# A change to a kernel

A Trainium2 kernel in raw Bass. Each change is traced through the code before it is run; then its result is given, and at the end why.

## The inputs

From the reference program:

~~~python
D_MODEL = 2048
BATCH = 1
SEQ = 256
DEPTH = 2
N_A = DEPTH // 2
N_B = DEPTH - N_A
EXPAND = 2
D_INNER = EXPAND * D_MODEL
SSM_HEAD_DIM = 64
N_SSM_HEADS = D_INNER // SSM_HEAD_DIM
D_STATE = 128
N_GROUPS = 8
HEADS_PER_GROUP = N_SSM_HEADS // N_GROUPS
CONV_W = 4
CONV_DIM = D_INNER + 2 * N_GROUPS * D_STATE
IN_DIM = D_INNER + CONV_DIM + N_SSM_HEADS
CHUNK = 128
DIFF_HEAD_DIM = 64
N_DIFF_HEADS = D_MODEL // (2 * DIFF_HEAD_DIM)
Q_BLOCK = 128
NUM_BUCKETS = 32
MAX_DISTANCE = 128
D_FF = 4 * D_MODEL
NORM_EPS = 1e-6
kernel_name = "yoco_mamba2_diffattn_block"
~~~

The reference program's inputs, by name, type and shape:

~~~text
x: float32 [1, 256, 2048]
a_in_proj: float32 [1, 2048, 10304]
a_conv_w: float32 [1, 4, 6144]
a_conv_b: float32 [1, 6144]
a_dt_bias: float32 [1, 64]
a_A_log: float32 [1, 64]
a_D: float32 [1, 64]
a_gate_norm_w: float32 [1, 4096]
a_out_proj: float32 [1, 4096, 2048]
kv_norm_w: float32 [2048]
w_k: float32 [2048, 2048]
w_v: float32 [2048, 2048]
rel_bias: float32 [32, 16]
b_w_q: float32 [1, 2048, 2048]
b_lambda_q1: float32 [1, 64]
b_lambda_k1: float32 [1, 64]
b_lambda_q2: float32 [1, 64]
b_lambda_k2: float32 [1, 64]
b_subln_w: float32 [1, 128]
b_out_proj: float32 [1, 2048, 2048]
norm_pre_mix: float32 [2, 2048]
norm_post_mix: float32 [2, 2048]
norm_pre_mlp: float32 [2, 2048]
norm_post_mlp: float32 [2, 2048]
mlp_w1: float32 [2, 2048, 8192]
mlp_w2: float32 [2, 8192, 2048]
~~~

## The kernel

This version passes the check below. Parts that the changes do not touch are left out, as marked.

~~~python
from contextlib import ExitStack
import numpy as np
import concourse.bass as bass
from concourse import mybir
F32 = mybir.dt.float32
F32R = mybir.dt.float32r
I32 = mybir.dt.int32
BF16 = mybir.dt.bfloat16
ALU = mybir.AluOpType
ACT = mybir.ActivationFunctionType
AX = mybir.AxisListType.X
P = 128
D = 2048
S = 256
MT = S // P
DI = 2 * D
G = 8
R = 8
PD = 64
NS = 128
NH = G * R
TAPS = 4
# ... lines 23 to 27 left out
HG = 4
# ... lines 29 to 31 left out
BLK = 512
KT = D // P
NT = D // BLK
PIECES = 4
BUCKETS = 32
MAX_DISTANCE = 128
LAMBDA_INIT = 0.8 - 0.6 * float(np.exp(-0.3))
MASKED = -1.0e30
# ... lines 40 to 52 stand in the diff
def bucket_bounds():
    exact = BUCKETS // 2
# ... lines 55 to 71 left out
        self.raw, self.split = n % RING, n % LEAD
        self.used = number + 1
        self.arrived = 16 * (n // RING + 1)
class Phase:
    def __init__(self, slabs, blocks, before, per_block=1):
        self.slabs, self.blocks, self.per_block, self.next = slabs, blocks, per_block, None
        self.first = self.block0 = self.ready0 = 0
# ... lines 79 to 83 left out
    def slab(self, k, t=0, per=0):
        if per == 0 and k >= self.slabs:
            return self.next.slab(k - self.slabs) if self.next else None
        assert per % LEAD == 0 and per % RING == 0
        n = self.first + k
        slab = Slab(n, n + t * per)
        slab.arrived += t * (16 * per // RING)
# ... lines 91 to 96 stand in the diff
    return isinstance(g, int) and g == blocks - 1
class Tally:
    def __init__(self, engine, sem):
        self.engine, self.sem, self.base, self.k, self.at = engine, sem, 0, 0, 0
    def mark(self, ins):
        ins.then_inc(self.sem, 1)
        self.k += 1
    def wait(self, back=0):
        self.engine.wait_ge(self.sem, self.at + self.k - back)
# ... lines 106 to 114 left out
def piece(n):
    return slice(n * D // PIECES, (n + 1) * D // PIECES)
def build(nc, w, out):
    mix = Phase(1 + 20 + 7 * 28 + 8, G, None)
    mlp0 = Phase(8 + 7 * 32 + 24, FF // BLK, mix)
    att = Phase(4 * 24 + 4 * 8, QG, mlp0, per_block=HG)
    mlp1 = Phase(8 + 7 * 32 + 24, FF // BLK, att)
    in_proj, out_proj = w["a_in_proj"][0], w["a_out_proj"][0]
# ... lines 123 to 129 stand in the diff
    MLP_FIRST = units(("up", 8), ("next", 8))
# ... lines 131 to 147 left out
    with ctx:
        def sb(name, shape, dt=F32, stack=ctx):
            return stack.enter_context(nc.sbuf_tensor(name, shape, dt))
        rooms = {}
        def halves(name, shape, phase, stack=ctx):
            n = shape[1] * shape[2]
            room = stack.enter_context(nc.sbuf_tensor(name, [P, 2 * n + phase // 4], F32R, align_bytes=UNIT))
            rooms[name] = room
            return [room[:, phase // 4 + i * n:phase // 4 + (i + 1) * n].rearrange("p (k n) -> p k n", k=shape[1])
                    for i in range(2)]
        def features_in(room, start):
            return [room[:, start + i * 4 * S:start + (i + 1) * 4 * S].rearrange("p (f s) -> p f s", f=4) for i in range(2)]
        def sem(name):
            return ctx.enter_context(nc.semaphore(name))
# ... lines 162 to 168 stand in the diff
        junk = sb("junk", [P, 2 * MT, BLK], BF16)
        ident = sb("ident", [P, P])
        ones = sb("ones", [P, P])
        rs_row = sb("rs_row", [P, S])
# ... lines 173 to 176 left out
        ssy, ssh = part[:, :, 0:NT], part[:, :, NT:]
        stat = sb("stat", [P, 22])
        sum_y, sum_h, rsy, rsh, ssg, rsg, rsa, rs_x, rs_h, rs_a, rs_k = (
            stat[:, 2 * i:2 * i + 2] for i in range(11))
        neglam = sb("neglam", [P, 4])
        rs_q = sb("rs_q", [P, MT])
        ps = ctx.enter_context(nc.psum_tensor("ps", [P, 8, BLK], F32))
        mem = ExitStack()
        def mb(name, shape, dt=F32):
            return sb(name, shape, dt, mem)
        par_rows = mb("par_rows", [P, 4, P])
# ... lines 188 to 190 left out
        pre = mb("pre", [P, 6, TAPS - 1 + S])
        conv = mb("conv", [P, 6, S])
        xs = mb("xs", [P, MT, BLK])
# ... lines 194 to 196 left out
        zs = mb("zs", [P, 4, S])
# ... lines 198 to 205 left out
        hd = mb("hd", [P, 3, NH])
# ... lines 207 to 212 left out
        dcol = mb("dcol", [P, NH // 2])
        cumt = mb("cumt", [NH, S])
        cpar = mb("cpar", [P, TAPS + 1, 6])
# ... lines 216 to 240 left out
        cum_dram = nc.dram_tensor("cum_scratch", [NH, S], F32, kind="Internal").ap()
        bias_dram = nc.dram_tensor("bias_scratch", [HEADS, P + S], F32, kind="Internal").ap()
# ... lines 243 to 249 stand in the diff
            sem("postw_in"), sem("cum_out"), sem("cumb_in"), sem("bias_out"), sem("tab_in"))
        y_zeroed, acc_added, half_added = sem("y_zeroed"), sem("acc_added"), sem("half_added")
        y_sq, yw_ready, h_new, h_sq, rms_ready = sem("y_sq"), sem("yw_ready"), sem("h_new"), sem("h_sq"), sem("rms_ready")
        rows_cleared = sem("rows_cleared")
        xt_done, x_hi, x_lo = sem("xt_done"), sem("x_hi"), sem("x_lo")
        b_hi, h_ready, u_ready = sem("b_hi"), sem("h_ready"), sem("u_ready")
        xk_hi, xk_lo, rs_spread, rs_row_ready = sem("xk_hi"), sem("xk_lo"), sem("rs_spread"), sem("rs_row_ready")
        dve_chain, act_chain, pool_chain = sem("dve_chain"), sem("act_chain"), sem("pool_chain")
        dt_rows = sem("dt_rows")
# ... lines 259 to 265 stand in the diff
            sem("spread_done"), sem("xs_ready"), sem("pool_ready"), sem("cb_ready"), sem("mt_ready"))
        state_done, state_ready, y_done, zs_ready = (
            sem("state_done"), sem("state_ready"), sem("y_done"), sem("zs_ready"))
        gated, g_sq, g_added, g_summed, sums_read, ecb_ready = (
            sem("gated"), sem("g_sq"), sem("g_added"), sem("g_summed"), sem("sums_read"), sem("ecb_ready"))
# ... lines 271 to 274 left out
        lam_ready, lam_e, subw_ready = sem("lam_ready"), sem("lam_e"), sem("subw_ready")
# ... lines 276 to 278 left out
        def _(sp):
# ... lines 280 to 288 left out
            def mix_load(s, unit, i, g):
                if unit == "dt":
                    load(s, in_proj[:, DT0:DT0 + NH], 16)
                elif unit == "xs":
                    load(s, tile(in_proj, 256 * i, 256, XBC0 + g * BLK, BLK), 2)
                elif unit == "bc":
                    load(s, tile(in_proj, 1024 * (i % 2), 1024, (B0, C0)[i // 2] + g * NS, NS), 8)
                elif unit == "z":
# ... lines 297 to 323 stand in the diff
            for k, (unit, i) in enumerate(MIX_LAST):
# ... lines 325 to 363 left out
        def _(pool):
# ... lines 365 to 370 left out
            chain.wait()
            g_.affine_select(out=ident[:, :], in_=ident[:, :], compare_op=ALU.not_equal, fill=1.0, base=0,
# ... lines 373 to 387 stand in the diff
            for b in range(BUCKETS):
                lo, hi = P + bounds[b], P + bounds[b + 1]
# ... lines 390 to 393 left out
            def zero_y(r):
                pool.wait_ge(x_lo, KT // 2 * (r + 1))
                for nt in range(NT):
                    last = g_.memset(y[:, :, nt * BLK:(nt + 1) * BLK], 0.0)
                last.then_inc(y_zeroed, 1)
# ... lines 399 to 406 left out
            def group(g):
# ... lines 408 to 442 left out
                g_.tensor_tensor(out=yg[:, :, :], in0=conv[:, 0:4, :], in1=column_bcast(dcol[:, bass.ds(g * 4, 4)], S),
                                 op=ALU.mult).then_inc(pool_ready, 1)
# ... lines 445 to 450 stand in the diff
            chain.leave(G - 1, 4)
# ... lines 452 to 468 left out
        @block.scalar
# ... lines 470 to 480 stand in the diff
                for n in ns:
                    t, p = n // PIECES, n % PIECES
                    if n >= 2 * MT:
                        act.wait_ge(h_sq, MT * PIECES * r + n + 1 - 2 * MT)
                    square_sum(n % (2 * MT), h[:, t, piece(p)], ssh[:, t, p:p + 1], h_sq)
            def x_half(i, bank, dst, col, done):
# ... lines 487 to 490 left out
                last.then_inc(done, 1)
            def x_halves(r, tiles, col):
                for i in tiles:
# ... lines 494 to 501 stand in the diff
                        if (nt, t) == (NT - 1, 0):
                            act.wait_ge(half_added, r + 1)
                        else:
                            act.wait_ge(acc_added, NT * (ph.block0 + ph.blocks - 1) + nt + 1)
                        square_sum(MT * (nt % 2) + t, y[:, t, nt * BLK:(nt + 1) * BLK], ssy[:, t, nt:nt + 1], y_sq)
            def block_hi(dst):
                for f in range(4):
                    last = sc.activation(dst[:, f, :], yg[:, f, :], ACT.Copy, scale=gpar[:, f:f + 1])
# ... lines 510 to 559 stand in the diff
                    last.then_inc(silu_done, 1)
                if (unit, i) == SILU_BC[z_first]:
                    act.wait_ge(conv_done, 2 * g + 2)
# ... lines 563 to 578 left out
                if (unit, i) == STATE[z_first]:
# ... lines 580 to 597 stand in the diff
                    body(unit, i)
# ... lines 599 to 611 left out
                def first_step(unit, i):
                    if unit == "up" and i < 3:
                        x_halves(r, range(2 * i + 2, 2 * i + 4), col)
                    if unit == "up" and i in (3, 4):
                        act.wait_ge(h_new, H_STEPS * r)
                        square_sums(r, range(4 * (i - 3), 4 * (i - 2)))
                    if (unit, i) == RS_USED:
                        spread_rs(r)
                        up(0, 0)
                    if (unit, i) == ("next", 7):
                        up(1, 1)
# ... lines 623 to 681 left out
        @block.vector
# ... lines 683 to 691 stand in the diff
                chain.wait()
# ... lines 693 to 714 left out
            def diagonal(rs, done):
                for t in range(MT):
                    ve.tensor_scalar(diag[:, t, :], ident[:, :], rs[:, t:t + 1], None, ALU.mult).then_inc(done, 1)
            def steps(ph, first_k, order, body, t=0, per=0, urgent=False, early=None):
                for k, (unit, i) in enumerate(order):
                    ahead = ph.slab(first_k + k + LEAD, t, per)
                    if early:
                        early(unit, i)
                    if urgent and k == len(order) - 1:
                        dve.wait_ge(slab_used, ph.slab(first_k + k).used)
# ... lines 725 to 731 stand in the diff
                    body(unit, i)
# ... lines 733 to 745 left out
            def inverse_rms_of_h(r):
                dve.wait_ge(h_sq, MT * PIECES * (r + 1))
                link(ve.reduce_sum(sum_h, ssh, AX))
                inverse_rms(rsh, sum_h, D, 1e-6)
# ... lines 750 to 756 left out
            def x_halves(r, tiles, col):
                for i in tiles:
                    dve.wait_ge(x_hi, KT // 2 * r + i + 1)
                    x_half(i, TURN_BANKS[i], xhi, xlo, col, x_lo)
# ... lines 761 to 807 left out
            def gate_factor(g):
                dve.wait_ge(g_summed, g)
                ve.tensor_copy(ssg, ps[:, 7, 0:MT]).then_inc(sums_read, 1)
# ... lines 811 to 821 stand in the diff
                    link(ve.tensor_tensor(out=lamv[:, 2 * i, :], in0=lamv[:, 2 * i, :], in1=lamv[:, 2 * i + 1, :], op=ALU.mult))
                    last = ve.reduce_sum(neglam[:, i:i + 1], lamv[:, 2 * i, :], AX)
                last.then_inc(lam_ready, 1)
# ... lines 825 to 837 stand in the diff
                link(ve.tensor_scalar(tmp[:, 0, :, :], tmp[:, 2, :, :], 1.0, None, ALU.is_equal))
# ... lines 839 to 845 left out
                link(ve.tensor_tensor(out=dt[:, :, :], in0=dt[:, :, :], in1=tmp[:, 3, :, :], op=ALU.add))
# ... lines 847 to 884 stand in the diff
                    first_step(unit, i)
# ... lines 886 to 891 left out
                if (unit, i) == (("z", 1) if z_first else ("xs", 4)):
                    dve.wait_ge(cumb_in, 16 * (g + 1))
                    dve.wait_ge(gcum_ready, g + 1)
                    if not first:
                        dve.wait_ge(y_done, g)
                    for c in range(MT):
                        for r in range(R):
# ... lines 899 to 927 stand in the diff
                    dve.wait_ge(spread_done, 2 * g + 2)
# ... lines 929 to 932 left out
                if (unit, i) == INTRA[z_first]:
                    dve.wait_ge(cb_ready, g + 1)
                    for c in range(MT):
                        dve.wait_ge(decay_done, 2 * g + c + 1)
                        ve.tensor_tensor(out=m[:, c, :, :], in0=m[:, c, :, :],
# ... lines 938 to 944 stand in the diff
                    by_bank = yg[:, :, :].rearrange("p (b f) s -> p b (f s)", b=2)
# ... lines 946 to 949 left out
                    chain.wait()
# ... lines 951 to 957 stand in the diff
                steps(mix, 21, MIX_BODY, lambda u, i: mix_step(False, t + 1, u, i), t, 28)
# ... lines 959 to 963 left out
            def mlp(ph, r, col):
# ... lines 965 to 980 left out
                def first_step(unit, i):
                    if unit == "up" and i < 3:
                        x_halves(r, range(2 * i + 2, 2 * i + 4), col)
                    if (unit, i) == ("up", 5):
                        inverse_rms_of_h(r)
                        diagonal(rsh, rms_ready)
# ... lines 987 to 993 stand in the diff
                def step(unit, i, b):
# ... lines 995 to 1051 left out
            def att_step(first, g, unit, i):
# ... lines 1053 to 1062 left out
                if unit in "qk" and not first:
# ... lines 1064 to 1070 stand in the diff
                    attend(i - 8, g)
                if unit in OUT_BLOCK:
                    if (unit, i) == ("out0", 0):
                        dve.wait_ge(y_zeroed, 3)
# ... lines 1075 to 1085 left out
        def _(pe):
            te = nc.tensor
            def three(outs, lhs, rhs, start, stop):
                (lh, ll), (rh, rl) = lhs, rhs
# ... lines 1090 to 1097 stand in the diff
                for f in range(cols // P):
                    for j in range(tiles):
                        k = i * tiles + j
                        dst = ps[:, banks[f // 2], (f % 2 + half) * S:(f % 2 + half + 1) * S]
                        c = slice(f * P, (f + 1) * P)
# ... lines 1103 to 1111 stand in the diff
                        c = slice(t * P, (t + 1) * P)
                        if cols == BLK:
                            dst, start = ps[:, bank + t, :], k == 0
                        else:
                            dst, start = ps[:, bank, t * cols:(t + 1) * cols], k == 0 and t == 0
                        last = three(dst, (x[0][:, k, c], x[1][:, k, c]), (wh[:, j, :], wl[:, j, :]),
                                     start=start, stop=(i == slabs - 1 and j == tiles - 1))
                last.then_inc(slab_used, 1)
# ... lines 1120 to 1131 left out
            def output(ph, s, i, b, block, banks=OUT_BANKS):
                nt = i // 2
                if i == 0:
                    pe.wait_ge(h_ready, ph.features(b))
                a = 4 * (ph.block0 + b) + nt
# ... lines 1137 to 1147 stand in the diff
                        pe.wait_ge(xk_lo, i - 5)
                for j in range(2):
                    for t in range(MT):
                        k = 2 * i + j
                        last = te.transpose(ps[:, TURN_BANKS[i], j * S + t * P:j * S + (t + 1) * P], h[:, t, k * P:(k + 1) * P],
                                            ident[:, :])
                last.then_inc(xt_done, 1)
            def keep_awake(times=AWAKE, bank=TURN_BANKS[4]):
                for n in range(times):
                    te.transpose(ps[:, bank, (n % 4) * P:(n % 4 + 1) * P], ident[:, :], ident[:, :])
            def spread_rs(r, bank):
                pe.wait_ge(rms_ready, MT * (r + 1))
                for t in range(MT):
                    last = te.matmul(ps[:, bank, t * P:(t + 1) * P], ones[:, :], diag[:, t, :], start=True, stop=True,
                                     skip_group_check=True)
# ... lines 1163 to 1171 stand in the diff
                    last = te.transpose(ps[:, 2, i * P:(i + 1) * P], par_rows[:, i, :], ident[:, :])
                last.then_inc(par_t, 1)
            def spread(g):
                pe.wait_ge(silu_done, 2 * g + 2)
# ... lines 1176 to 1185 left out
            def mix_step(first, g, unit, i, s):
# ... lines 1187 to 1200 left out
                    feature_major(s, i, (3, 4), x)
# ... lines 1202 to 1208 stand in the diff
                            pe.wait_ge(acc_added, 4 * (G - 2) + 1)
                    else:
                        if i == 4:
                            pe.wait_ge(pre_ready, 3 * g + 2)
# ... lines 1213 to 1215 left out
                if (unit, i) == ("xs", 5) and not first:
# ... lines 1217 to 1228 stand in the diff
                    for c in range(MT):
# ... lines 1230 to 1262 left out
            def sum_squares(g):
                pe.wait_ge(g_added, g)
                for c in range(MT):
                    last = te.matmul(ps[:, 7, c:c + 1], zs[:, 0, c * P:(c + 1) * P], ones[:, 0:1], start=True, stop=True,
# ... lines 1267 to 1286 stand in the diff
            for k, (unit, i) in enumerate(MIX_LAST):
# ... lines 1288 to 1357 left out
            def att_step(first, g, unit, i, s):
                if unit == "q":
                    feature_major(s, i, (0, 1), x)
                if unit == "k":
                    feature_major(s, i, (3, 4), xk)
# ... lines 1363 to 1369 stand in the diff
                            pe.wait_ge(h_ready, att.features(g - 1))
# ... lines 1371 to 1417 left out
~~~

## The check

Each version is built for the chip and then run in the instruction-level simulator with its race detector on. The run must end, and the outputs must be finite and agree with the reference within bounds. A version can fail by a data race, a semaphore race, a deadlock, NaN or inf, wrong values, a read of memory that it has not written, or a refusal by the build. The simulator fills memory that was never written with NaN and refuses most reads of bytes that still belong to an earlier tile.

## Change 1, to the kernel above

~~~diff
--- before.py
+++ after.py
@@ -40,13 +40,14 @@
 LEAD = 4
 SLAB = 1024
 SMALL_LOADS = 9
-X_PIECE = (0, 1, 2, 2, 3, 3, 4, 4)
 RING = 4
 UNIT = 512
-X_PHASE, KV_PHASE, B_PHASE = 32, 0, (0, 0)
+X_PHASE, KV_PHASE, B_PHASE = 32, 32, (0, 0)
+SLOT = SLAB + UNIT // 4
+SHIFT = {"v": KV_PHASE // 4}
 TURN_BANKS = (3, 4, 5, 6, 2, 7, 3, 4)
 H_PIECES = ((0, 256), (256, 512), (512, 1024), (1024, 1536), (1536, 2048))
-AWAKE = 40
+AWAKE, FIRST_AWAKE = 40, 16
 H_STEPS = MT * len(H_PIECES)
 SEED_BITS, SEED_SLOPE, SEED_PLUS = 0x5F1FFFF9, 0.703952253, 2.38924456
 CUBIC = 0.375 ** 0.5
@@ -91,6 +92,8 @@
         return slab
     def features(self, b):
         return self.ready0 + self.per_block * (b + 1)
+def shift_ahead(order, k):
+    return SHIFT.get(order[k + LEAD][0], 0) if k + LEAD < len(order) else 0
 def above(value, floor=0):
     return not isinstance(value, int) or value > floor
 def is_last(g, blocks=QG):
@@ -123,7 +126,8 @@
     w_q, w_k, w_v, o_proj = w["b_w_q"][0], w["w_k"], w["w_v"], w["b_out_proj"][0]
     def units(*names):
         return [(n, i) for n, c in names for i in range(c)]
-    MIX_FIRST = units(("xs", 4)) + units(("dt", 1)) + units(("xs", 8))[4:] + units(("bc", 4), ("z", 8))
+    MIX_FIRST = units(("xs", 5)) + units(("dt", 1)) + units(("xs", 8))[5:] + units(("bc", 4), ("z", 8))
+    FIRST_TURNS = {0: (0, 1), 1: (2, 3), 2: (4,), 3: (5,), 4: (6, 7)}
     MIX_BODY = units(("xs", 8), ("bc", 4), ("acc", 8), ("z", 8))
     MIX_LAST = units(("xs", 8), ("bc", 4), ("z", 8), ("acc", 8))
     ACC = units(("acc", 8))
@@ -162,7 +166,7 @@
         h = sb("h", [P, MT, D])
         y = sb("y", [P, MT, D])
         raw = sb("raw", [P, RING, SLAB])
-        whi, wlo = halves("whl", [P, LEAD, SLAB], 0)
+        whi, wlo = halves("whl", [P, LEAD, SLOT], 0)
         xhi, xlo = halves("xhl", [P, KT, S], X_PHASE)
         b0 = halves("bhl0", [P, 4, S], B_PHASE[0])
         postw = sb("postw", [P, D])
@@ -243,7 +247,8 @@
         raw_in = [sem(f"raw_in{i}") for i in range(RING)]
         hi_ready, lo_ready, slab_used = sem("hi_ready"), sem("lo_ready"), sem("slab_used")
         consts_ready, small_in, norm_in = sem("consts_ready"), sem("small_in"), sem("norm_in")
-        x_in = [sem(f"x_in{n}") for n in range(len(H_PIECES))]
+        x_in = [sem(f"x_in{n}") for n in range(PIECES)]
+        x_scaled = [sem(f"x_scaled{n}") for n in range(PIECES)]
         heads_in, rel_in, lam_in = sem("heads_in"), sem("rel_in"), sem("lam_in")
         par_t, par_ready = sem("par_t"), sem("par_ready")
         postw_in, cum_out, cumb_in, bias_out, tab_in = (
@@ -259,7 +264,7 @@
         dt_done, dt_v, dt_e, dt_l, da_ready, cum_done, cum_ready = (
             sem("dt_done"), sem("dt_v"), sem("dt_e"), sem("dt_l"), sem("da_ready"), sem("cum_done"), sem("cum_ready"))
         cumt_done, cumt_ready, expd_ready = sem("cumt_done"), sem("cumt_ready"), sem("expd_ready")
-        cpar_ready, gcum_ready, z_scaled = sem("cpar_ready"), sem("gcum_ready"), sem("z_scaled")
+        cpar_ready, gcum_ready = sem("cpar_ready"), sem("gcum_ready")
         pre_ready, conv_done, silu_done = sem("pre_ready"), sem("conv_done"), sem("silu_done")
         seg_done, decay_done = sem("seg_done"), sem("decay_done")
         spread_done, xs_ready, pool_ready, cb_ready, mt_ready = (
@@ -297,27 +302,23 @@
                     load(s, tile(in_proj, 256 * i, 256, g * BLK, BLK), 2)
                 else:
                     load(s, tile(out_proj, (g - 1) * BLK + 256 * (i % 2), 256, BLK * (i // 2), BLK), 2)
-            def x_load(n):
-                lo, hi = H_PIECES[n]
-                sp.dma_start(h[:, :, lo:hi], w["x"][0, :, lo:hi].rearrange("(t p) n -> p t n", p=P)).then_inc(x_in[n], 16)
             def rows(dst, lo, vec):
                 n = vec.shape[0] // P
                 sp.dma_start(dst[lo:lo + n, :], vec.rearrange("(r c) -> r c", c=P)).then_inc(small_in, 16)
-            for k, pieces in enumerate(((0,), (1,), (2,), (3, 4))):
-                for n in pieces:
-                    x_load(n)
-                mix_load(mix.slab(k), *MIX_FIRST[k], 0)
-            sp.wait_ge(rows_cleared, 1)
-            for tap in range(TAPS):
-                rows(par_rows[:, 1 + tap // 2, :], 48 * (tap % 2), w["a_conv_w"][0, tap])
-            rows(par_rows[:, 3, :], 0, w["a_conv_b"][0])
-            rows(par_rows[:, 0, :], 32, w["norm_pre_mlp"].rearrange("l d -> (l d)"))
-            rows(par_rows[:, 0, :], 64, w["kv_norm_w"])
-            rows(par_rows[:, 0, :], 80, w["a_gate_norm_w"][0])
-            rows(par_rows[:, 0, :], 112, w["b_subln_w"][0])
+            for n in range(PIECES):
+                src = w["x"][0, :, piece(n)]
+                sp.dma_start(h[:, :, piece(n)], src.rearrange("(t p) n -> p t n", p=P)).then_inc(x_in[n], 16)
             for k, (unit, i) in enumerate(MIX_FIRST):
-                if k >= LEAD:
-                    mix_load(mix.slab(k), unit, i, 0)
+                mix_load(mix.slab(k), unit, i, 0)
+                if k == LEAD - 1:
+                    sp.wait_ge(rows_cleared, 1)
+                    for tap in range(TAPS):
+                        rows(par_rows[:, 1 + tap // 2, :], 48 * (tap % 2), w["a_conv_w"][0, tap])
+                    rows(par_rows[:, 3, :], 0, w["a_conv_b"][0])
+                    rows(par_rows[:, 0, :], 32, w["norm_pre_mlp"].rearrange("l d -> (l d)"))
+                    rows(par_rows[:, 0, :], 64, w["kv_norm_w"])
+                    rows(par_rows[:, 0, :], 80, w["a_gate_norm_w"][0])
+                    rows(par_rows[:, 0, :], 112, w["b_subln_w"][0])
             with sp.Fori(0, G - 2) as t:
                 for k, (unit, i) in enumerate(MIX_BODY):
                     mix_load(mix.slab(21 + k, t, 28), unit, i, t + 1)
@@ -373,15 +374,13 @@
                              pattern=[[-1, P]], channel_multiplier=1)
             g_.affine_select(out=causal[:, :], in_=causal[:, :], compare_op=ALU.is_ge, fill=0.0, base=0,
                              pattern=[[1, P]], channel_multiplier=-1).then_inc(consts_ready, 1)
+            pool.wait_ge(x_in[PIECES - 1], 16)
             for i, name in enumerate(("a_dt_bias", "a_A_log", "a_D")):
                 pool.dma_start(hd[:, i, :], w[name][0].partition_broadcast(P)).then_inc(heads_in, 16)
             for i, name in enumerate(("b_lambda_q1", "b_lambda_k1", "b_lambda_q2", "b_lambda_k2")):
                 pool.dma_start(lamv[:, i, :], w[name][0].partition_broadcast(P)).then_inc(lam_in, 16)
             pool.dma_start(relrow[:, :], w["rel_bias"].rearrange("b h -> h b"), allow_slow_non_contiguous=True)\
                 .then_inc(rel_in, 16)
-            for nt in range(NT):
-                last = g_.memset(y[:, :, nt * BLK:(nt + 1) * BLK], 0.0)
-            last.then_inc(y_zeroed, 1)
             pool.wait_ge(rel_in, 16)
             bounds = bucket_bounds()
             g_.memset(bias_row[:, 0:P], MASKED)
@@ -445,6 +444,7 @@
             pool.wait_ge(par_ready, 2)
             group(0)
             pool.dma_start(postw[:, :], w["norm_post_mix"][0].partition_broadcast(P)).then_inc(postw_in, 16)
+            zero_y(0)
             with pool.Fori(0, G - 1) as t:
                 chain.enter(t, 4)
                 group(t + 1)
@@ -470,11 +470,11 @@
         def _(act):
             chain = Tally(act, act_chain)
             sc = nc.scalar
-            def split(s):
+            def split(s, lo=0):
                 act.wait_ge(raw_in[s.raw], s.arrived)
                 if above(s.n, LEAD - 1):
                     act.wait_ge(slab_used, s.n - LEAD + 1)
-                sc.activation(whi[:, s.split, :], raw[:, s.raw, :], ACT.Copy).then_inc(hi_ready, 1)
+                sc.activation(whi[:, s.split, lo:lo + SLAB], raw[:, s.raw, :], ACT.Copy).then_inc(hi_ready, 1)
             def square_sum(slot, src, dst, done):
                 sc.activation(junk[:, slot, 0:src.shape[-1]], src, ACT.Square, accum_out=dst).then_inc(done, 1)
             def square_sums(r, ns):
@@ -494,8 +494,8 @@
                     act.wait_ge(xt_done, KT // 2 * r + i + 1)
                     x_half(i, TURN_BANKS[i], xhi, col, x_hi)
             def spread_rs(r):
-                act.wait_ge(rs_spread, r + 1)
-                sc.activation(rs_row[:, :], ps[:, 2 if r == 2 else 6, 0:S], ACT.Copy).then_inc(rs_row_ready, 1)
+                act.wait_ge(rs_spread, r)
+                sc.activation(rs_row[:, :], ps[:, {1: 6, 2: 2, 3: 6}[r], 0:S], ACT.Copy).then_inc(rs_row_ready, 1)
             def output_norm(ph, r, i):
                 for nt in {2: (0,), 4: (1,), 6: (2,), 7: (3,)}.get(i, ()):
                     for t in range(MT):
@@ -510,50 +510,71 @@
                 last.then_inc(b_hi, 1)
             act.wait_ge(rows_cleared, 1)
             act.dma_start(par_rows[0:32, 0, :], w["norm_pre_mix"].rearrange("l (r c) -> (l r) c", c=P)).then_inc(norm_in, 16)
+            for p in range(PIECES):
+                act.wait_ge(x_in[p], 16)
+                if p >= 2:
+                    act.wait_ge(h_sq, MT * (p - 1))
+                for t in range(MT):
+                    square_sum(MT * (p % 2) + t, h[:, t, piece(p)], ssh[:, t, p:p + 1], h_sq)
             act.wait_ge(par_t, 1)
             sc.activation(par[:, 0:32], ps[:, 2, 0:32], ACT.Copy).then_inc(par_ready, 1)
             act.wait_ge(par_ready, 1)
-            for k in range(LEAD):
-                x_halves(0, (k,), 0)
-                split(mix.slab(k))
-            x_halves(0, (4, 5), 0)
+            def scale_x(p):
+                act.wait_ge(x_scaled[0], 2 * MT)
+                for t in range(MT):
+                    sc.activation(y[:, t, piece(p)], h[:, t, piece(p)], ACT.Copy, scale=rsh[:, t:t + 1]).then_inc(x_scaled[p], 1)
+            split(mix.slab(0))
+            x_halves(0, (0,), 0)
+            split(mix.slab(1))
+            scale_x(1)
+            x_halves(0, (1,), 0)
+            split(mix.slab(2))
+            x_halves(0, (2,), 0)
+            scale_x(2)
+            split(mix.slab(3))
+            x_halves(0, (3,), 0)
+            scale_x(3)
             def first_step(unit, i):
-                if unit == "xs" and i in (0, 1):
-                    x_halves(0, (6 + i,), 0)
-                if unit == "xs" and i in (2, 3):
-                    for n in range(len(H_PIECES)):
-                        act.wait_ge(x_in[n], 16)
-                    square_sums(0, range(4 * (i - 2), 4 * (i - 1)))
-                if (unit, i) == ("xs", 4):
+                if unit == "xs" and i < 2:
+                    x_halves(0, (4 + i,), 0)
+                if (unit, i) == ("xs", 2):
+                    x_halves(0, (6, 7), 0)
+                if (unit, i) == ("xs", 5):
                     act.wait_ge(dt_v, 1)
                     sc.activation(tmp[:, 1, :, :], tmp[:, 0, :, :], ACT.Exp, scale=-1.0)
                     sc.activation(hd[:, 1, :], hd[:, 1, :], ACT.Exp).then_inc(dt_e, 1)
-                    act.wait_ge(lam_ready, 1)
-                    sc.activation(neglam[:, 2:4], neglam[:, 0:2], ACT.Exp).then_inc(lam_e, 1)
                     act.wait_ge(dt_l, 1)
                     sc.activation(tmp[:, 3, :, :], tmp[:, 2, :, :], ACT.Ln).then_inc(dt_e, 1)
-                if (unit, i) == ("xs", 5):
+                if (unit, i) == ("xs", 6):
                     act.wait_ge(par_t, 2)
                     sc.activation(par[:, 32:], ps[:, 2, 32:], ACT.Copy).then_inc(par_ready, 1)
                     act.wait_ge(par_ready, 2)
                     sc.mul(subw[:, :], par[:, 112:113], 1.0 - LAMBDA_INIT).then_inc(subw_ready, 1)
-                if (unit, i) == ("xs", 7):
-                    spread_rs(0)
                 if (unit, i) == ("bc", 1):
                     act.wait_ge(cum_ready, 1)
                     sc.activation(todend[:, :], todend[:, :], ACT.Exp).then_inc(expd_ready, 1)
+                    act.wait_ge(lam_ready, 1)
+                    sc.activation(neglam[:, 2:4], neglam[:, 0:2], ACT.Exp).then_inc(lam_e, 1)
             def mix_step(first, g, unit, i):
                 z_first = first or is_last(g, G)
                 group = g + 1 if unit == "acc" else g
                 last_group = is_last(g, G)
+                if first:
+                    first_step(unit, i)
                 if ((unit, i) == ("xs", 1) and not first) or ((unit, i) == ("acc", 1) and last_group):
                     act.wait_ge(gated, group)
                     sc.activation(zs[:, :, :], yg[:, :, :], ACT.Square).then_inc(g_sq, 1)
                 if ((unit, i) == ("xs", 2) and not first) or ((unit, i) == ("acc", 2) and last_group):
                     block_hi(last_b[0] if unit == "acc" else bhi[0])
-                if first:
-                    first_step(unit, i)
+                if (unit, i) == ("xs", 7):
+                    if not first:
+                        act.wait_ge(silu_done, 2 * g)
+                    for b in range(2):
+                        sc.activation(pre[:, 2 * b:2 * b + 2, TAPS - 1:], ps[:, b, :].rearrange("p (f s) -> p f s", f=2),
+                                      ACT.Copy).then_inc(pre_ready, 1)
                 if (unit, i) == ("bc", 3):
+                    sc.activation(pre[:, 4:6, TAPS - 1:], ps[:, 2, :].rearrange("p (f s) -> p f s", f=2),
+                                  ACT.Copy).then_inc(pre_ready, 1)
                     act.wait_ge(conv_done, 2 * g + 1)
                     for f in range(4):
                         last = sc.activation(conv[:, f, :], conv[:, f, :], ACT.Silu, bias=cpar[:, TAPS, f:f + 1])
@@ -580,18 +601,17 @@
                     act.wait_ge(state_done, g + 1)
                     sc.activation(state[:, :], ps[:, 7, :], ACT.Copy).then_inc(state_ready, 1)
                 if (unit, i) == ("z", 7):
-                    act.wait_ge(z_scaled, g + 1)
-                    sc.activation(zs[:, :, :], zs[:, :, :], ACT.Silu).then_inc(zs_ready, 1)
+                    sc.activation(zs[:, :, :].rearrange("p (b f) s -> p b (f s)", b=2), ps[:, 3:5, :], ACT.Silu).then_inc(zs_ready, 1)
             def steps(ph, first_k, order, body, t=0, per=0, urgent=False):
                 for k, (unit, i) in enumerate(order):
                     ahead = ph.slab(first_k + k + LEAD, t, per)
                     if urgent and k == len(order) - 1:
                         body(unit, i)
                         if ahead:
-                            split(ahead)
+                            split(ahead, shift_ahead(order, k))
                         continue
                     if ahead:
-                        split(ahead)
+                        split(ahead, shift_ahead(order, k))
                         act.wait_ge(hi_ready, ahead.used)
                     else:
                         act.wait_ge(slab_used, ph.slab(first_k + k).used)
@@ -683,9 +703,10 @@
         def _(dve):
             chain = Tally(dve, dve_chain)
             ve = nc.vector
-            def split(s):
+            def split(s, lo=0):
                 dve.wait_ge(hi_ready, s.n + 1)
-                ve.tensor_tensor(out=wlo[:, s.split, :], in0=raw[:, s.raw, :], in1=whi[:, s.split, :].bitcast(F32),
+                ve.tensor_tensor(out=wlo[:, s.split, lo:lo + SLAB], in0=raw[:, s.raw, :],
+                                 in1=whi[:, s.split, lo:lo + SLAB].bitcast(F32),
                                  op=ALU.subtract).then_inc(lo_ready, 1)
             def link(ins):
                 chain.mark(ins)
@@ -725,7 +746,7 @@
                         body(unit, i)
                         continue
                     if ahead:
-                        split(ahead)
+                        split(ahead, shift_ahead(order, k))
                         dve.wait_ge(lo_ready, ahead.used)
                     else:
                         dve.wait_ge(slab_used, ph.slab(first_k + k).used)
@@ -811,11 +832,15 @@
                 dve.wait_ge(sums_read, g)
                 inverse_rms(rsg, ssg, BLK, 1e-5)
             ve.memset(par_rows[:, :, :], 0.0).then_inc(rows_cleared, 1)
+            inverse_rms_of_h(0)
+            for k in range(2):
+                for t in range(MT):
+                    cols = slice(k * S, (k + 1) * S)
+                    ve.tensor_scalar(y[:, t, cols], h[:, t, cols], rsh[:, t:t + 1], None, ALU.mult).then_inc(x_scaled[0], 1)
             dve.wait_ge(par_ready, 1)
             for k in range(LEAD):
+                split(mix.slab(k))
                 x_halves(0, (k,), 0)
-                split(mix.slab(k))
-            x_halves(0, (4, 5), 0)
             def lambdas():
                 dve.wait_ge(lam_in, 64)
                 for i in range(2):
@@ -825,13 +850,14 @@
             def time_steps():
                 dve.wait_ge(heads_in, 48)
                 dve.wait_ge(dt_done, 1)
-                for c in range(MT):
-                    chain.mark(ve.scalar_tensor_tensor(out=dt[:, c, :], in0=ps[:, 7, c * NH:(c + 1) * NH], scalar=rsh[:, c:c + 1],
-                                                       in1=hd[:, 0, :], op0=ALU.mult, op1=ALU.add))
-                chain.wait()
+                link(ve.tensor_tensor(out=dt[:, :, :], in0=ps[:, 7, 0:2 * NH].rearrange("p (c n) -> p c n", c=MT),
+                                      in1=hd[:, 0, :].unsqueeze(1).to_broadcast([P, MT, NH]), op=ALU.add))
                 link(ve.tensor_scalar(tmp[:, 0, :, :], dt[:, :, :], -1.0, None, ALU.mult))
                 ve.tensor_tensor(out=tmp[:, 0, :, :], in0=tmp[:, 0, :, :], in1=dt[:, :, :], op=ALU.max).then_inc(dt_v, 1)
                 link(ve.tensor_scalar(dt[:, :, :], dt[:, :, :], 0.0, None, ALU.max))
+                for half in range(2):
+                    rows = slice(half * PD, (half + 1) * PD)
+                    ve.tensor_copy(dcol[rows, :], hd[rows, 2, half::2])
                 dve.wait_ge(dt_e, 1)
                 ve.tensor_scalar(tmp[:, 2, :, :], tmp[:, 1, :, :], 1.0, None, ALU.add).then_inc(dt_l, 1)
                 dve.wait_ge(dt_l, 1)
@@ -847,38 +873,52 @@
                 ve.scalar_tensor_tensor(out=da[:, :, :], in0=dt[:, :, :], scalar=-1.0,
                                         in1=hd[:, 1, :].unsqueeze(1).to_broadcast([P, MT, NH]),
                                         op0=ALU.mult, op1=ALU.mult).then_inc(da_ready, 1)
-                for half in range(2):
-                    rows = slice(half * PD, (half + 1) * PD)
-                    ve.tensor_copy(dcol[rows, :], hd[rows, 2, half::2])
-                dve.wait_ge(lam_e, 1)
-                link(ve.tensor_tensor(out=neglam[:, 1:2], in0=neglam[:, 3:4], in1=neglam[:, 2:3], op=ALU.subtract))
-                link(ve.tensor_scalar(neglam[:, 0:1], neglam[:, 1:2], -LAMBDA_INIT, None, ALU.add))
+            def dt_out(unit, i):
+                if unit == "dt":
+                    dve.wait_ge(slab_used, mix.slab(5).used)
+                    ve.tensor_copy(cumt[:, :], ps[0:NH, 7, 0:S]).then_inc(dt_rows, 1)
             def first_step(unit, i):
-                if unit == "xs" and i in (0, 1):
-                    x_halves(0, (6 + i,), 0)
-                if unit == "dt":
-                    ve.tensor_copy(cumt[:, :], ps[0:NH, 7, 0:S]).then_inc(dt_rows, 1)
-                    inverse_rms_of_h(0)
-                    dve.wait_ge(consts_ready, 1)
-                    diagonal(rsh, rms_ready)
-                    lambdas()
-                if (unit, i) == ("xs", 4):
+                if unit == "xs" and i < 2:
+                    x_halves(0, (4 + i,), 0)
+                if (unit, i) == ("xs", 2):
+                    x_halves(0, (6, 7), 0)
+                if (unit, i) == ("xs", 5):
                     time_steps()
-                if (unit, i) == ("xs", 7):
-                    dve.wait_ge(rs_row_ready, 1)
                 if (unit, i) == ("bc", 0):
                     mix_cum()
-                if (unit, i) == ("bc", 2):
+                    lambdas()
+                if (unit, i) == ("bc", 1):
                     dve.wait_ge(cumt_done, 1)
                     ve.tensor_copy(cumt[:, :], ps[0:NH, 7, 0:S]).then_inc(cumt_ready, 1)
-            def times_rs(dst, src, done):
-                ve.tensor_tensor(out=dst, in0=src.rearrange("p (f s) -> p f s", s=S),
-                                 in1=rs_row[:, :].unsqueeze(1).to_broadcast([P, dst.shape[1], S]), op=ALU.mult).then_inc(done, 1)
+                    convolve(True, 0, "xs")
+                if (unit, i) == ("z", 0):
+                    dve.wait_ge(lam_e, 1)
+                    link(ve.tensor_tensor(out=neglam[:, 1:2], in0=neglam[:, 3:4], in1=neglam[:, 2:3], op=ALU.subtract))
+                    link(ve.tensor_scalar(neglam[:, 0:1], neglam[:, 1:2], -LAMBDA_INIT, None, ALU.add))
             def mix_cum():
                 dve.wait_ge(cum_done, 1)
                 link(ve.tensor_copy(cum[:, :, :], ps[:, 7, 0:2 * NH].rearrange("p (c n) -> p c n", c=MT)))
                 ve.tensor_tensor(out=todend[:, :], in0=ps[:, 7, 2 * NH:3 * NH], in1=cum[:, 0, :],
                                  op=ALU.subtract).then_inc(cum_ready, 1)
+            def convolve(first, g, unit):
+                lo, hi = (0, 4) if unit == "xs" else (4, 6)
+                dve.wait_ge(cpar_ready, g + 1)
+                dve.wait_ge(pre_ready, 3 * g + (2 if unit == "xs" else 3))
+                if not first:
+                    dve.wait_ge(spread_done, 2 * g)
+                    dve.wait_ge(y_done, g)
+                for f in range(lo, hi):
+                    chain.mark(ve.tensor_scalar(conv[:, f, :], pre[:, f, 0:S], cpar[:, 0, f:f + 1], None, ALU.mult))
+                for tap in range(1, TAPS):
+                    for f in range(lo, hi):
+                        chain.wait(back=hi - lo - 1)
+                        ins = ve.scalar_tensor_tensor(
+                            out=conv[:, f, :], in0=pre[:, f, tap:tap + S], scalar=cpar[:, tap, f:f + 1],
+                            in1=conv[:, f, :], op0=ALU.mult, op1=ALU.add)
+                        if (tap, f) == (TAPS - 1, hi - 1):
+                            ins.then_inc(conv_done, 1)
+                        else:
+                            chain.mark(ins)
             def mix_step(first, g, unit, i):
                 z_first = first or is_last(g, G)
                 if first:
@@ -899,29 +939,8 @@
                             last = ve.tensor_scalar(m[:, c, r, :], cumb[:, r, c * P:(c + 1) * P], gcum[:, c, r:r + 1], 0.0,
                                                     ALU.subtract, ALU.min)
                     last.then_inc(seg_done, 1)
-                if (unit, i) in (("xs", 7), ("bc", 3)):
-                    lo, hi = (0, 4) if unit == "xs" else (4, 6)
-                    if not first:
-                        dve.wait_ge(conv_done, 2 * g + (unit == "bc"))
-                    for b in range(lo // 2, hi // 2):
-                        times_rs(pre[:, 2 * b:2 * b + 2, TAPS - 1:], ps[:, b, :], pre_ready)
-                    dve.wait_ge(cpar_ready, g + 1)
-                    dve.wait_ge(pre_ready, 3 * g + (2 if unit == "xs" else 3))
-                    if not first:
-                        dve.wait_ge(spread_done, 2 * g)
-                        dve.wait_ge(y_done, g)
-                    for f in range(lo, hi):
-                        chain.mark(ve.tensor_scalar(conv[:, f, :], pre[:, f, 0:S], cpar[:, 0, f:f + 1], None, ALU.mult))
-                    for tap in range(1, TAPS):
-                        for f in range(lo, hi):
-                            chain.wait(back=hi - lo - 1)
-                            ins = ve.scalar_tensor_tensor(
-                                out=conv[:, f, :], in0=pre[:, f, tap:tap + S], scalar=cpar[:, tap, f:f + 1],
-                                in1=conv[:, f, :], op0=ALU.mult, op1=ALU.add)
-                            if (tap, f) == (TAPS - 1, hi - 1):
-                                ins.then_inc(conv_done, 1)
-                            else:
-                                chain.mark(ins)
+                if (unit, i) in (("xs", 7), ("bc", 3)) and not (first and unit == "xs"):
+                    convolve(first, g, unit)
                 if unit == "acc":
                     add_output(mix, g - 1, i, MIX_LAST_BANKS if is_last(g, G) else MIX_OUT_BANKS)
                 if (unit, i) == SPREAD[z_first]:
@@ -938,7 +957,6 @@
                                          in1=cbm[:, c, :].unsqueeze(1).to_broadcast([P, R, P]), op=ALU.mult)\
                             .then_inc(mt_ready, 1)
                 if (unit, i) == ("z", 7):
-                    times_rs(zs[:, :, :], ps[:, 3:5, :].rearrange("p b n -> p (b n)"), z_scaled)
                     dve.wait_ge(y_done, g + 1)
                     dve.wait_ge(pool_ready, g + 1)
                     dve.wait_ge(ecb_ready, g + 1)
@@ -951,7 +969,7 @@
                     link(ve.tensor_tensor(out=yg[:, :, P:], in0=yg[:, :, P:], in1=carried, op=ALU.add))
                     dve.wait_ge(zs_ready, g + 1)
                     ve.tensor_tensor(out=yg[:, :, :], in0=yg[:, :, :], in1=zs[:, :, :], op=ALU.mult).then_inc(gated, 1)
-            steps(mix, 0, MIX_FIRST, lambda u, i: mix_step(True, 0, u, i))
+            steps(mix, 0, MIX_FIRST, lambda u, i: mix_step(True, 0, u, i), early=dt_out)
             dve.wait_ge(y_zeroed, 1)
             with dve.Fori(0, G - 2) as t:
                 chain.enter(t, 39)
@@ -987,7 +1005,7 @@
                     if (unit, i) == RS_USED:
                         if r == 1:
                             dve.wait_ge(bias_out, 16)
-                        dve.wait_ge(rs_row_ready, r + 1)
+                        dve.wait_ge(rs_row_ready, r)
                         up(0, 0)
                     if (unit, i) == ("next", 7):
                         up(1, 1)
@@ -1064,7 +1082,7 @@
                     attend(i + 8 * (unit == "k"), g - 1)
                 if (unit, i) == ("k", 7):
                     if first:
-                        dve.wait_ge(rs_row_ready, 3)
+                        dve.wait_ge(rs_row_ready, 2)
                     ve.tensor_tensor(out=kt_[:, :, :], in0=ps[:, 3:5, :].rearrange("p b (f s) -> p (b f) s", f=2),
                                      in1=rs_row[:, :].unsqueeze(1).to_broadcast([P, HG, S]), op=ALU.mult).then_inc(k_copied, 1)
                 if unit == "v":
@@ -1090,8 +1108,8 @@
                 te.matmul(outs, lh, rh, start=start, stop=False, skip_group_check=True)
                 te.matmul(outs, lh, rl, start=False, stop=False, skip_group_check=True)
                 return te.matmul(outs, ll, rh, start=False, stop=stop, skip_group_check=True)
-            def slot(s, tiles):
-                return [t[:, s.split, :].rearrange("p (t n) -> p t n", t=tiles) for t in (whi, wlo)]
+            def slot(s, tiles, lo=0):
+                return [t[:, s.split, lo:lo + SLAB].rearrange("p (t n) -> p t n", t=tiles) for t in (whi, wlo)]
             def feature_major(s, i, banks, x, tiles=2, cols=BLK, half=0, last_i=7):
                 pe.wait_ge(lo_ready, s.n + 1)
                 wh, wl = slot(s, tiles)
@@ -1103,9 +1121,9 @@
                         last = three(dst, (wh[:, j, c], wl[:, j, c]), (x[0][:, k, :], x[1][:, k, :]),
                                      start=(k == 0 and f % 2 + half == 0), stop=(i == last_i and j == tiles - 1))
                 last.then_inc(slab_used, 1)
-            def token_major(s, i, slabs, bank, x, tiles=2, cols=BLK):
+            def token_major(s, i, slabs, bank, x, tiles=2, cols=BLK, lo=0):
                 pe.wait_ge(lo_ready, s.n + 1)
-                wh, wl = slot(s, tiles)
+                wh, wl = slot(s, tiles, lo)
                 for t in range(MT):
                     for j in range(tiles):
                         k = i * tiles + j
@@ -1137,11 +1155,19 @@
                 if i % 2 == 0 and ph is not mix and (nt >= 2 or ph in (mlp0, mlp1) or is_last(b, ph.blocks) or (ph is att and b == 2)):
                     pe.wait_ge(acc_added, a - 1)
                 token_major(s, i % 2, 2, banks[nt], block)
+            def transpose_scaled_x(i):
+                p = i // 2
+                pe.wait_ge(x_scaled[p], MT * (i + 1) if p == 0 else MT)
+                if i >= 6:
+                    pe.wait_ge(x_lo, i - 5)
+                for j in range(2):
+                    for t in range(MT):
+                        k = 2 * i + j
+                        last = te.transpose(ps[:, TURN_BANKS[i], j * S + t * P:j * S + (t + 1) * P], y[:, t, k * P:(k + 1) * P],
+                                            ident[:, :])
+                last.then_inc(xt_done, 1)
             def transpose_x(r, i):
-                if r > 0:
-                    pe.wait_ge(h_new, H_STEPS * (r - 1) + MT * (X_PIECE[i] + 1))
-                else:
-                    pe.wait_ge(x_in[X_PIECE[i]], 16)
+                pe.wait_ge(h_new, H_STEPS * (r - 1) + MT * (1, 2, 3, 3, 4, 4, 5, 5)[i])
                 if i >= 6:
                     pe.wait_ge(x_lo, KT // 2 * r + i - 5)
                     if r == 2:
@@ -1163,9 +1189,10 @@
                 last.then_inc(rs_spread, 1)
             x, xk = (xhi, xlo), (khi, klo)
             pe.wait_ge(consts_ready, 1)
-            keep_awake(8, 0)
             pe.wait_ge(norm_in, 16)
             te.transpose(ps[:, 2, 0:32], par_rows[0:32, 0, :], ident[0:32, 0:32]).then_inc(par_t, 1)
+            pe.wait_ge(h_sq, MT * (PIECES - 1))
+            keep_awake(FIRST_AWAKE, 0)
             def turn_rows():
                 pe.wait_ge(small_in, 16 * SMALL_LOADS)
                 for i in range(4):
@@ -1202,7 +1229,7 @@
                 if unit == "acc":
                     if last_group:
                         if i == 2:
-                            pe.wait_ge(z_scaled, G)
+                            pe.wait_ge(zs_ready, G)
                         if i == 4:
                             pe.wait_ge(gated, G)
                         if i == 6:
@@ -1217,12 +1244,10 @@
                     sum_squares(g)
                 if (unit, i) == ("acc", 5) and last_group:
                     sum_squares(G)
-                if first and (unit, i) == ("xs", 4):
+                if first and (unit, i) == ("xs", 5):
                     turn_dt()
                     turn_rows()
-                if first and (unit, i) == ("xs", 6):
-                    spread_rs(0, 6)
-                if first and (unit, i) == ("xs", 7):
+                if first and (unit, i) == ("bc", 0):
                     decays()
                 if first and (unit, i) == ("bc", 1):
                     pe.wait_ge(cum_ready, 1)
@@ -1267,20 +1292,15 @@
                                      skip_group_check=True)
                 last.then_inc(g_summed, 1)
             for k, (unit, i) in enumerate(MIX_FIRST):
-                if k < 4:
-                    if k == 2:
-                        pe.wait_ge(par_ready, 1)
-                    transpose_x(0, 2 * k)
-                    transpose_x(0, 2 * k + 1)
-                if k == 0:
-                    keep_awake(12, 0)
-                if unit == "xs":
-                    pe.wait_ge(x_lo, i + 1)
+                for n in FIRST_TURNS.get(k, ()):
+                    transpose_scaled_x(n)
                 if unit == "dt":
                     pe.wait_ge(x_lo, KT // 2)
                     head_major(mix.slab(k))
-                else:
-                    mix_step(True, 0, unit, i, mix.slab(k))
+                    continue
+                if unit == "xs":
+                    pe.wait_ge(x_lo, i + 1)
+                mix_step(True, 0, unit, i, mix.slab(k))
             with pe.Fori(0, G - 2) as t:
                 for k, (unit, i) in enumerate(MIX_BODY):
                     mix_step(False, t + 1, unit, i, mix.slab(21 + k, t, 28))
@@ -1363,7 +1383,7 @@
                 if unit == "v":
                     if i == 0 and not first:
                         pe.wait_ge(o_ready, MT * HG * g)
-                    token_major(s, i, 8, 5, xk)
+                    token_major(s, i, 8, 5, xk, lo=SHIFT[unit])
                     if i == 1:
                         pe.wait_ge(k_copied, g + 1)
                         if not first:
~~~

### Trace

1. The diff, hunk by hunk.
 - Constants: `X_PIECE` goes, `KV_PHASE` 0 to 32, `SLOT` = 1024 + 128 = 1152, `SHIFT["v"]` = 8, `FIRST_AWAKE` = 16.
 - `shift_ahead` gives the offset for the slab split `LEAD` steps ahead.
 - `MIX_FIRST`: dt moves from index 4 to 5; `FIRST_TURNS` maps steps to transposes.
 - `whl` halves grow to `[P, 4, 1152]`.
 - Semaphores: `x_in` has 4 entries, `x_scaled` is new, `z_scaled` goes.
 - SP: x in four pieces of 512 columns, the nine row loads after slab 3.
 - Pool: waits for x piece 3; the early zeroing of `y` becomes `zero_y(0)` after `group(0)`.
 - ACT: `split` with `lo`; `spread_rs` counts from `r`; squares first, `scale_x`, PSUM copies to `pre` and SiLU from banks 3 and 4.
 - DVE: `split` with `lo`; early `inverse_rms_of_h(0)` and scaling into `y`; `time_steps` without rs; `dt_out`; `convolve`; the mix `diagonal(rsh, rms_ready)` is removed; `rs_row_ready` waits drop by one.
 - PE: `lo` in `slot`, `transpose_scaled_x`, reordered first loop, `spread_rs(0, 6)` removed, `zs_ready` in place of `z_scaled`.

2. Slots. `whi[:, s.split, lo:lo + SLAB]` spans at most 8..1032 of 1152, in bounds. ACT, DVE and `token_major(..., lo=SHIFT[unit])` use the same offset for "v", provided v is never among the first four units of an order; the attention orders are left out. The growth is 2 × 4 × 128 × 4 = 4096 bytes per partition; the total cannot be formed from the printed allocations.

3. Startup squares. ACT waits `x_in[p]`, then does two squares per piece; p = 2 waits `h_sq` ≥ 2 and p = 3 waits ≥ 4 before reusing junk slots 0..1 and 2..3. The total is 8. `inverse_rms_of_h(0)` waits `MT * PIECES * 1` = 8, so DVE sees every x piece landed. Closed.

4. Scaling. DVE makes four increments of `x_scaled[0]` (columns 0..256 for both t, then 256..512). ACT's `scale_x(p)` waits for 4, which also orders its read of `rsh`, then makes two increments of `x_scaled[p]`. PE transpose 0 waits 2, transpose 1 waits 4, transposes 2 and 3 wait `x_scaled[1]` ≥ 2, up to 7 with `x_scaled[3]`. The columns match: i = 4 reads 1024..1280, in piece 2. Closed.

5. Does the lost `pe.wait_ge(par_ready, 1)` expose bank 2? Transpose 4 writes bank 2, from which ACT copied `par[:, 0:32]`. Transpose 4 waits `x_scaled[2]`, raised by ACT only after `act.wait_ge(par_ready, 1)`. That line closes it.

6. First trips of the loop, for a deadlock.
 - k = 0: PE does transposes 0 and 1, then waits `x_lo` ≥ 1 and `lo_ready` ≥ 1. ACT splits slab 0 and takes half 0; DVE follows with split 0 and half 0. It proceeds.
 - k = 1: transposes 2 and 3 need `scale_x(1)`, which ACT issues before half 1. It proceeds.
 - k = 2, 3: transposes 4 and 5 need `scale_x(2)`, issued after half 2, which needs only transpose 2.
 - k = 4: transposes 6 and 7 need `x_scaled[3]` and `x_lo` ≥ 1, 2; ACT takes those halves at its step ("xs", 2), where `split(slab 6)` needs `slab_used` ≥ 3, already met.
 - k = 5: dt needs `x_lo` ≥ 8 and slab 5, split by DVE at its step 1. `dt_out` waits `slab_used` ≥ 6, after DVE has already split slabs 6 to 8.
 No cycle here.

7. Is `y` shared safely? `zero_y(0)` waits `x_lo` ≥ 8, after all transposes of `y`; `dve.wait_ge(y_zeroed, 1)` precedes the first accumulation. Closed.

8. The moved PSUM reads. At ("xs", 7), k = 8, ACT's split of slab 12 waits `slab_used` ≥ 9, so banks 0 and 1 are complete before the copies into `pre`. `convolve(True, 0, "xs")` at ("bc", 1) waits `pre_ready` ≥ 2; ("bc", 3) waits 3. The convolution keeps 4 + 11 + 2 + 5 = 22 marks per body, so the printed `chain.enter(t, 39)` is not disturbed. For bank 3 and 4, `pe.wait_ge(zs_ready, G)` follows ACT's SiLU. Since x is scaled before the split, dropping the rs products in `time_steps`, `pre` and `zs` keeps the values.

9. `decays` at ("bc", 0): DVE's `mix_cum` at the same unit waits `cum_done`; PE reaches it after `da_ready` from ("xs", 5), which depends on ACT's two `dt_e` steps at ("xs", 5). It proceeds. `lambdas` at ("bc", 0) precedes ACT's `lam_ready` wait at ("bc", 1), and `lam_e` is awaited at ("z", 0). Closed.

10. The waits that went with the removed rs of the mix phase. The old pass r = 0 consisted of `diagonal(rsh, rms_ready)` on DVE, `spread_rs(0, 6)` on PE, `spread_rs(0)` on ACT and `rs_row_ready` ≥ 1. All four are gone. The shifted counters:
 - ACT: `act.wait_ge(rs_spread, r)`, so 1 for r = 1. Matches.
 - DVE: `dve.wait_ge(rs_row_ready, r)`, and 2 in attention. Matches.
 - PE: `pe.wait_ge(rms_ready, MT * (r + 1))`. Is it altered by any hunk? The hunk at old 1137 ends at old 1147 with offset +26 afterwards, and the next starts at old 1163, new 1189, again offset +26. The definition of `spread_rs` lies between them and is unchanged.

11. Count `rms_ready` by hand. `diagonal` raises it once per t, so MT = 2 per call. Before: mix gave 2, then mlp0 (r = 1) at ("up", 5) gave 4, which meets 2 × (1 + 1) = 4. After: the mix call is deleted and nothing replaces it; the new `inverse_rms_of_h(0)` goes straight to `tensor_scalar` writes that raise `x_scaled[0]`. So mlp0's ("up", 5) raises `rms_ready` to 2, while PE waits for 4.

12. Can a later increment rescue it? The next call belongs to r = 2. DVE at `RS_USED` in mlp0 stops at `dve.wait_ge(rs_row_ready, 1)`. That needs ACT's `spread_rs(1)`, which waits `rs_spread` ≥ 1, which only PE's `spread_rs` raises, after the wait for 4. DVE therefore never reaches r = 2. Some mlp lines are left out, but one `diagonal` of MT per pass is what the wait `MT * (r + 1)` of the passing version counts. PE, ACT and DVE stay in a cycle.

13. Remaining places. `transpose_x` for r ≥ 1 waits `h_new` with (1, 2, 3, 3, 4, 4, 5, 5), equal to the old `X_PIECE[i] + 1`. The bank 2 read of `par[:, 32:]` against the bc products depends on lines left out and is not judged.

14. Weighing. The mix phase reads as consistent, with scaling through `y` ordered by `x_scaled` and `x_lo`. The certain fault is the unshifted `rms_ready` threshold in PE's `spread_rs`: it asks for 4 in the first MLP when only 2 can come, on every schedule. The forecast is a hang at the first rs spread of mlp0.

Verdict before the run: it deadlocks (chance of passing: 4 in 100).

### Result

The version deadlocked.

~~~text
DeadlockException: Deadlock detected!
simulate(): machine quiescent with 42 timeline(s) still parked — deadlock:
  core 0 I-1324: parked on SemWait { wait: SyncWait { sync_type: semaphore, id: 132, ant_name: Some("yw_ready"), wait_mode: sem_ge_imm, wait_value: Some(8), wait_reg: None }, receive_overhead_ns: 8 }
  core 0 I-2052: parked on SemWait { wait: SyncWait { sync_type: semaphore, id: 106, ant_name: Some("slab_used"), wait_mode: sem_ge_imm, wait_value: Some(235), wait_reg: None }, receive_overhead_ns: 8 }
  core 0 I-378: parked on SemWait { wait: SyncWait { sync_type: semaphore, id: 105, ant_name: Some("lo_ready"), wait_mode: sem_ge_reg, wait_value: None, wait_reg: Some("SP_tmp_370") }, receive_overhead_ns: 0 }
  core 0 I-4678: parked on SemWait { wait: SyncWait { sync_type: semaphore, id: 104, ant_name: Some("hi_ready"), wait_mode: sem_ge_imm, wait_value: Some(239), wait_reg: None }, receive_overhead_ns: 7 }
  core 0 I-9411: parked on SemWait { wait: SyncWait { sync_type: semaphore, id: 135, ant_name: Some("rms_ready"), wait_mode: sem_ge_imm, wait_value: Some(4), wait_reg: None }, receive_overhead_ns: 29 }
[cut]
~~~

## Trying a fix

Step 11 found it: the parked wait `rms_ready` ≥ 4 is PE's `spread_rs` with r = 1, against the 2 raised so far. ACT (`slab_used` ≥ 235) and DVE (`hi_ready` ≥ 239) park behind it, in the split of slab 238. PE's threshold must become `MT * r`.

~~~diff
--- before.py
+++ after.py
@@ -1183,5 +1183,5 @@
                     te.transpose(ps[:, bank, (n % 4) * P:(n % 4 + 1) * P], ident[:, :], ident[:, :])
             def spread_rs(r, bank):
-                pe.wait_ge(rms_ready, MT * (r + 1))
+                pe.wait_ge(rms_ready, MT * r)
                 for t in range(MT):
                     last = te.matmul(ps[:, bank, t * P:(t + 1) * P], ones[:, :], diag[:, t, :], start=True, stop=True,
~~~

With the mix call of `diagonal` gone, passes 1, 2 and 3 bring `rms_ready` to 2, 4 and 6, which are the new thresholds. They agree with the already shifted `rs_spread` and `rs_row_ready` waits, and PE still waits for both diagonals of its pass. The remaining risk is a second fault that the hang hid: the shifted v slots or `KV_PHASE` in the attention, or a count in left-out lines. A pass is the likelier outcome. Chance of passing: 80 in 100.

The patched version passed the check.

The pass confirms that the lowered threshold ends the hang and that no second fault shows in the simulator; the patched version was not run on a chip. The patch cures the fault: PE still waits for both diagonals of its pass, so it gives up no order and no part of the change. The try places ACT and DVE by the code's arithmetic, since the message does not name them. Its counts for the later passes rest partly on calls in left-out lines. The run tested no hunk alone.

## Why change 1 failed

The deciding rule comes from the code: a `wait_ge` never passes if the increments that can come before it cannot reach its value. In the earlier passing kernel the mix phase's own `diagonal(rsh, rms_ready)` supplied the first MT increments, which is what the `r + 1` in PE's threshold counted. A chip would hang too (not run); the Trainium skill's page "Debugging Trainium Hangs" lists unsatisfiable semaphore waits as a cause of hangs.

The trace in hindsight. The forecast was right, and step 11 decided it.

Step 12 likely misplaces DVE: "DVE at `RS_USED` in mlp0 stops at `dve.wait_ge(rs_row_ready, 1)`". The mix phase holds 1 + 20 + 196 + 8 = 225 slabs, so slab 238 is mlp0's index 13, split at step 9, likely `("next", 1)`. DVE is likely parked there, behind ACT's own wait for the same slab. The step's conclusion that DVE cannot reach r = 2 stands.

Step 12 rests partly on left-out mlp lines. The pass of the patched version settles in the simulator the bank 2 doubt of step 13.

To carry over. When a change removes one pass that fed a counting semaphore, recount every wait on it and on the semaphores further down its chain, including waits in unchanged functions between hunks.
